# A change to a kernel

A Trainium2 kernel in raw Bass. Each change is traced through the code before it is run; then its result is given, and at the end why.

## The inputs

From the reference program:

~~~python
D_MODEL = 1024
BATCH = 1
SEQ = 256
DEPTH = 2
CHUNK = 64
N_MIXERS = 2
N_A_LAYERS = (DEPTH + 1) // 2
N_B_LAYERS = DEPTH // 2
EPS = 1e-6
RET_HEADS = 4
RET_QK_DIM = D_MODEL // RET_HEADS
RET_V_DIM = 2 * RET_QK_DIM
RET_V_WIDTH = RET_HEADS * RET_V_DIM
RET_IN_WIDTH = 2 * D_MODEL + 2 * RET_V_WIDTH
ROPE_BASE = 10000.0
SGU_BLOCK = 128
SGU_GROUPS = 8
SGU_FFN = 6 * D_MODEL
SGU_HALF = SGU_FFN // 2
SGU_GROUP_DIM = SGU_HALF // SGU_GROUPS
PEER_HEADS = 8
PEER_NKEYS = 128
PEER_EXPERTS = PEER_NKEYS * PEER_NKEYS
PEER_KEY_DIM = 256
PEER_HALF = PEER_KEY_DIM // 2
PEER_TOPK = 16
PEER_TOKEN_BLOCK = 128
DEPTH_2 = 1
MEM_LEN = 256
ATT_WIDTH = D_MODEL // 2
HEAD_DIM = 64
N_ATT_HEADS = ATT_WIDTH // HEAD_DIM
CONV_WIDTH = D_MODEL - ATT_WIDTH
CONV_K = 3
DILATED_PATTERNS = ((128, 1), (512, 4), (2048, 16))
N_MEM_HEADS = 4
MEM_HEAD_DIM = D_MODEL // N_MEM_HEADS
D_FF = 4 * D_MODEL
NORM_EPS = 1e-6
NEG_INF = -1e30
IN_COLS = 3 * ATT_WIDTH + 3 * CONV_WIDTH
def setup_inputs(seed=0):
    out = dict(first_inputs(seed))
    for name, value in second_inputs(seed + 1).items():
        if name != "x":
            out[name + "_2"] = value
    return out
def setup_inputs(seed=0):
    import zlib
    import numpy as np
    out = dict(_drawn_inputs(seed))
    spreads = {}
    factors = {'sgu_b_in': 4.619,
     'sgu_ln_g': 4.043,
     'sgu_ln_b': 7.774,
     'g_mix_2': 3.757,
     'g_attn_out_2': 8.0,
     'g_conv_out_2': 8.0,
     'g_xattn_2': 8.0,
     'g_mem_2': 8.0,
     'g_mlp_2': 4.993,
     'g_final_2': 2.736}
    for name, (base, spread) in spreads.items():
        noise = np.random.default_rng([zlib.crc32(name.encode()), seed]).standard_normal(out[name].shape)
        drawn = base * np.exp(spread * noise) if base else spread * noise
        out[name] = __import__('jax').numpy.asarray(drawn.astype(out[name].dtype))
    for name, factor in factors.items():
        out[name] = (out[name] * factor).astype(out[name].dtype)
    return out
~~~

## The kernel

This version passes the check below. Parts that the changes do not touch are left out, as marked.

~~~python
import collections
from contextlib import ExitStack
import numpy as np
import concourse.bass as bass
from concourse import mybir
F32 = mybir.dt.float32
F32R = mybir.dt.float32r
BF16 = mybir.dt.bfloat16
I32 = mybir.dt.int32
U32 = mybir.dt.uint32
ALU = mybir.AluOpType
ACT = mybir.ActivationFunctionType
AX_X = mybir.AxisListType.X
P = 128
D = 1024
S = 256
# ... lines 17 to 68 left out
def matrices(w):
    out = [(("ret_in",), w["ret_w_in"][0], 8, range(12)), (("ret_out",), w["ret_w_out"][0], 16, range(2)),
            (("query", 0), w["peer_w_query"][0], 8, range(4)),
            (("sgu_v",), w["sgu_w_in"][0], 8, range(6, 12)), (("sgu_u",), w["sgu_w_in"][0], 8, range(6)),
            (("sgu_out",), w["sgu_w_out"][0], 24, range(2)),
# ... lines 74 to 83 left out
    at, before, held = [], [], {}
# ... lines 85 to 98 left out
STAGED = (6 * [[("arena", 20480), ("arena", 21504), ("mod", 4), ("mod", 5)]])[2:] + 2 * [[("arena", 20480), ("arena", 21504), ("arena", 17920), ("arena", 18944)]] \
    + 2 * [[("arena", 24576), ("mod", 4), ("mod", 5)]] + [[("arena", 24576), ("mod", 5)], [("arena", 21504), ("arena", 22528), ("arena", 23552)]]
SUMMED = [0, 1, 2, 3, 4, 5, 3, 3, 4, 5]
def ada_places():
    place, before, held = [], [], {}
# ... lines 104 to 116 left out
def sums_in_order():
    out = [("ret_in", c) for c in range(11)] + [("ret_y", 0), ("ret_y", 1), ("ret_in", 11), ("ret_y", 2), ("ret_y", 3)] + [("ret_out", c) for c in range(2)]
    out += [("query", 0, c) for c in range(4)] + [("peer", 0, t) for t in range(TT)]
    out += [("sgu_v", c) for c in range(6)] + [("sgu_u", c) for c in range(6)] + [("sgu_out", c) for c in range(2)]
# ... lines 121 to 126 left out
def small_in_order():
    def turned(n):
        return [("hT", n, t, g) for t, g in (sorted(ALL, key=lambda p: p[1]) if n in BY_HALVES else ALL)]
    def mods(*vs):
        return [("mod", v, half) for v in vs for half in range(2)]
# ... lines 132 to 149 left out
def two_blocks(nc, w, out):
    MATS = matrices(w)
    blocks, first_block_of = [], {}
    for name, ap, kt, ns in MATS:
        inner = len(ns) if name == ("w_out",) else 1
        for n in ns:
            first_block_of[name + (n,)] = len(blocks) + (n if inner > 1 else ns.index(n) * (kt // BK))
# ... lines 157 to 169 left out
    def block_of(mat, n, step):
        return first_block_of[mat + (n,)] + step * (2 if mat == ("w_out",) else 1)
# ... lines 172 to 179 left out
    kv_first = first_block_of[("mem_kv", 0)]
    query_first = [first_block_of[("query", l, 0)] for l in range(2)]
    paired = {i for l in range(2) for i in range(query_first[l] + 4, query_first[l] + 10)} | set(range(kv_first, kv_first + 10))
    high_at = [i % 2 if i in paired else i % RH for i in range(limit)]
    early = {query_first[l] + 4 + e: R + e for l in range(2) for e in range(2)}
# ... lines 185 to 194 left out
    ADA_AT, ADA_BEFORE = ada_places()
    with ExitStack() as ctx:
# ... lines 197 to 201 left out
        mod = sb("mod", [P, 2, 3, D])
# ... lines 203 to 233 left out
        ada_rows = {a: mod[:, a[1] // 3, a[1] % 3, :] if a[0] == "mod" else at(f"ada{a[1]}", a[1], D) for a in sorted(set(ADA_AT))}
# ... lines 235 to 251 left out
        p_h = nc.alloc_sbuf_tensor_at("p_h", [P, TT, D], F32, offset=gain_base)[:]
# ... lines 253 to 288 left out
        final_gain, mix_gain, x_gain, f_gain, out_gain = gain[:, 0, :], mod[:, 1, 1, :], gain[:, 1, :], gain[:, 0, :], gain[:, 1, :]
# ... lines 290 to 310 left out
        ada_used, bias_zero = sem("ada_used"), sem("bias_zero")
# ... lines 312 to 316 left out
        keys_in = sem("keys_in")
# ... lines 318 to 375 left out
        for a in ADA_AT:
            ada_loads[a] += 1
            ada_landed.append((ada_in[a], 16 * ada_loads[a]))
        def summed(v):
            return mod[:, SUMMED[v - 2] // 3, SUMMED[v - 2] % 3, :]
# ... lines 381 to 384 left out
        for after, count in zip((25, 25, 26, 27, 28, 29), RET_LATER):
            taken_after += count * [after]
        assert len(taken_after) == 6 * KD
        for c in range(12):
            taken_after += [first_block_of[("sgu_v", 6)] + 2 + 2 * c + n for n in range(2)]
        taken_after += [first_block_of[("sgu_out", 0)] + 3] + [first_block_of[("sgu_out", 1)] + n for n in (2, 2, 2, 3, 4, 5, 5)]
        loaded_after = collections.defaultdict(list)
        for j in range(len(ADA_AT)):
            ahead = 3 if j < 6 * KD else 2
            start = R - 1 if j < 6 * KD else first_block_of[("sgu_v", 6)] + 3
            last_of_product = first_block_of[("sgu_out", 1)] + 5 if j - 6 * KD in (28, 29) else 0
            loaded_after[max(start, last_of_product, taken_after[j - ahead] + 2 if j >= ahead else 0)].append(j)
        behind_rows = {first_block_of[("sgu_v", 6)] + 2: TT * PICKS, first_block_of[("w_in", 2)] + 2: 2 * TT * PICKS}
        def load_ada(eng, j):
            (l, part), k, old = MODS[2 + j // KD], j % KD, ADA_BEFORE[j]
            if old is not None:
                eng.wait_ge(ada_used, old + (1 if old % KD == KD - 1 else 2))
            if j == 0:
                eng.wait_ge(first_used, KD + 1)
            if ADA_AT[j] == ("arena", 21504) and j // KD == 9:
                eng.wait_ge(v_ready, TT)
            if ADA_AT[j] == ("arena", 17920) and old is None:
                eng.wait_ge(scores_ready, RET_HEADS)
            eng.dma_start(ada_rows[ADA_AT[j]], w["ada_w"][l, k * P:(k + 1) * P, part * D:(part + 1) * D]).then_inc(ada_landed[j][0], 16)
        def mod_of(v):
            l, part = MODS[v]
            return mod[:, part // 3, part % 3, :]
# ... lines 412 to 417 left out
        def wait_mod(eng, v):
            for half in range(2):
                eng.wait_ge(*taken_small(("mod", v, half)))
# ... lines 421 to 425 left out
        def _(sp):
# ... lines 427 to 432 left out
            for i in range(limit):
                if raw_before[i] is not None:
                    wait_block_free(sp, raw_before[i])
                if i in early:
                    l = query_first.index(i - 4 - early[i] + R)
                    if early[i] == R:
                        sp.wait_ge(sum_ready, SUM[("sgu_out", 1) if l else ("ret_out", 1)] + 1)
# ... lines 440 to 453 left out
        def _(pool):
# ... lines 455 to 499 left out
            def load_gain_and_bias(v):
# ... lines 501 to 506 left out
                if v > 2:
                    pool.wait_ge(ada_used, KD * (v - 3) + 1)
# ... lines 509 to 538 left out
        def _(pe):
# ... lines 540 to 584 left out
            def columns_product(name, mat, n, rhs, kt=KD, before=None, parts=None, during=None, tiles=range(4)):
# ... lines 586 to 589 left out
                for kb in parts:
                    if before:
                        before(kb)
                    i = first_block_of[mat + (n,)] + kb
# ... lines 594 to 606 left out
            def first_columns_product():
# ... lines 608 to 610 left out
                for kb in range(2):
                    i = first_block_of[name] + kb
# ... lines 613 to 628 left out
            def sum_mod(v):
                pe.wait_ge(ada_used, (v - 1) * KD)
                rows = summed(v)
                for half in range(2):
                    name = ("mod", v, half)
# ... lines 634 to 753 left out
            def peer(l):
                n = 1 + 2 * l
                turn_rows(n, p_h, (0,))
                first = first_block_of[("query", l, 0)]
# ... lines 758 to 810 left out
                turn_rows(n, p_h, (1,))
# ... lines 812 to 829 left out
                def between(s):
# ... lines 831 to 845 left out
                    if s == TURN_AT:
                        if l == 1:
                            pe.wait_ge(kv_ready, 4)
                        turn_rows(2 if l == 0 else 5, p_h if l == 0 else b_h, (0,))
# ... lines 850 to 883 left out
            def memory_block(c, kb):
# ... lines 885 to 890 left out
                high, low = split(first_block_of[("mem_kv", c)] + kb)
# ... lines 892 to 907 left out
            def sgu():
                turn_rows(2, p_h, (1,))
# ... lines 910 to 936 left out
                rows_product(("sgu_out", 0), ("sgu_out",), 0, s_us, CU, mix_next)
                rows_product(("sgu_out", 1), ("sgu_out",), 1, s_us, CU, lambda kb: sum_mod(10) if kb == 2 else None, apart=2)
# ... lines 939 to 1098 left out
        def _(dve):
# ... lines 1100 to 1122 left out
            def adas(count):
                for j in range(ada_done[0], ada_done[0] + count):
                    v, k = 2 + j // KD, j % KD
                    rows = ada_rows[ADA_AT[j]]
# ... lines 1127 to 1129 left out
                    if j:
                        dve.wait_ge(ada_used, j)
                    if k == KD - 1 and v > 7:
                        dve.wait_ge(small_ready, SMALL[("mod", v - 1, 1)] + 1)
                    did(V.scalar_tensor_tensor(out=summed(v) if k == KD - 1 else rows, in0=rows, scalar=col[:, k:k + 1], in1=ada_rows[ADA_AT[j - 1]] if k else bias_row,
                                               op0=ALU.mult, op1=ALU.add), ada_used, j + 1)
# ... lines 1136 to 1147 left out
            def scale_row(v):
                scaled[0] += 1
                dve.wait_ge(mod_gain_in, 16 * scaled[0])
                for half in range(2):
                    name, part = ("mod", v, half), slice(half * 512, (half + 1) * 512)
# ... lines 1153 to 1188 left out
            def first_half_scaled(h, scale):
                dve.sem_inc(x_half, 1)
                did(V.tensor_tensor(h[:, :, 0:512], x[:, :, 0:512], bc(scale[:, 0:512].unsqueeze(1), [P, TT, 512]), ALU.mult))
            def wait_tile(name, t):
                if t == 0:
                    dve.wait_ge(half_ready, {("ret_out", 1): 1, ("sgu_out", 1): 2, ("down", 1): 3}[name])
# ... lines 1195 to 1312 left out
            def retention():
# ... lines 1314 to 1357 left out
                first = first_block_of[("ret_out", 0)]
# ... lines 1359 to 1368 left out
                lows(first_block_of[("ret_out", 1)] + 2)
                add_product(("ret_out", 0), 0, r_tmp[:, :, :], mod[:, 0, 2, :])
                lows(first_block_of[("ret_out", 1)] + 3)
                scale_row(MOD[0, 4])
                first_half_scaled(p_h, mod[:, 1, 1, :])
                last_product_and_norm(1, ("ret_out", 1), r_tmp, mod[:, 0, 2, :], p_h, mod[:, 1, 1, :], mod[:, 1, 0, :], MOD[0, 3])
# ... lines 1375 to 1433 left out
            def choose_first(l):
# ... lines 1435 to 1475 left out
                lows(query_first[l] + 3)
# ... lines 1477 to 1487 left out
            def dot(l, s):
# ... lines 1489 to 1491 left out
                V.tensor_tensor_reduce(out=u, in0=u, in1=p_h[:, s // PICKS, :], scale=1.0, scalar=0.0, op0=ALU.mult, op1=ALU.add,
                                       accum_out=p_dot[:, n % DOTS:n % DOTS + 1]).then_inc(dot_ready, 1)
            def peer(l):
                first = query_first[l]
# ... lines 1496 to 1538 left out
            def begin_exit(l, t):
                add_last_experts(l) if t else add_experts(l, t)
                dve.sem_inc(x_ready, 1)
                if l == 0:
                    wait_mod(dve, MOD[1, 1])
                    did(V.tensor_tensor(p_h[:, t, :], x[:, t, :], mod[:, 0, 1, :], ALU.mult))
# ... lines 1545 to 1558 left out
            def end_exit(l, t):
                if l == 0:
                    wait_mod(dve, MOD[1, 0])
                    finish_tile(2, t, p_h, mod[:, 0, 0, :])
# ... lines 1563 to 1571 left out
            def add_last_experts(l):
                name = ("peer", l, 1)
                for g in range(2):
# ... lines 1575 to 1578 left out
                    did(V.tensor_tensor(p_tmp[:, half(g)], sum_of(name)[:, g, :], mod[:, 1, 2, half(g)], ALU.mult),
                        *(taken_sum(name) if g else (dve_step, None)))
                    settle()
                    did(V.tensor_tensor(x[:, 1, half(g)], x[:, 1, half(g)], p_tmp[:, half(g)], ALU.add), *((dve_step, None) if g else (x_exit, l + 1)))
                    settle()
            def add_experts(l, t):
                name = ("peer", l, t)
                dve.wait_ge(sum_ready, SUM[name] + 1)
                did(V.tensor_tensor(p_tmp.rearrange("p (a b) -> p a b", b=512), sum_of(name)[:, :, :],
                                    mod[:, 1, 2, :].rearrange("p (a b) -> p a b", b=512), ALU.mult), *taken_sum(name))
                settle()
                did(V.tensor_tensor(x[:, t, :], x[:, t, :], p_tmp, ALU.add))
                settle()
            def us_low(b):
                high = s_us[0][:, 2 * b:2 * b + 2, :].rearrange("p f (t i) -> p t f i", i=P)
                us = s_t[:, 4 + 2 * (b % 2):6 + 2 * (b % 2), :].rearrange("p f (t i) -> p t f i", i=P)
                low_of(s_us[1][:, :, 2 * b:2 * b + 2, :], high, us, signal=(us_done, b + 1))
            def sgu():
                did(V.memset(bias_row, 0.0), bias_zero, 2)
                def v_stats(c):
                    dve.wait_ge(v_gelu, c + 1)
                    for t in range(TT):
                        did(V.bn_stats(s_stats[:, t, c, :], s_v[:, t, c * BN:(c + 1) * BN]))
                for c in range(6):
                    name = ("sgu_v", c)
                    lows_and_adas(first_block_of[("sgu_v", 6 + c)] + 2, (1, 1))
                    if c == 0:
                        dve.wait_ge(sgu_in, 16 * 2)
                    dve.wait_ge(sum_ready, SUM[name] + 1)
                    vc = s_v[:, :, c * BN:(c + 1) * BN]
                    did(V.tensor_tensor(vc, sum_of(name)[:, :, :], bc(s_vbias[:, c * BN:(c + 1) * BN].unsqueeze(1), [P, TT, BN]), ALU.add),
                        *taken_sum(name))
                    settle()
                    dve.sem_inc(v_raw, 1)
                    if c:
                        v_stats(c - 1)
                for c in range(6):
                    lows_and_adas(first_block_of[("sgu_u", c)] + 2, (1, 1) if c < 5 else (1,))
                    if c == 0:
                        v_stats(5)
                        settle()
                        for t in range(TT):
                            did(V.bn_aggr(s_mean[:, t, :], s_stats[:, t].rearrange("p a b -> p (a b)")))
                        settle()
                        did(V.tensor_scalar(ms[:], s_mean[:, :, 1], 1.0, EPS, ALU.mult, ALU.add), v_ms, 1)
                        dve.wait_ge(ln_in, 16 * 2)
                    if c == 2:
                        dve.wait_ge(v_root, 1)
                        did(V.reciprocal(rstd[:], root[:]))
                        settle()
                    if c < 4:
                        t = c % 2
                        centre = c < 2
                        did(V.scalar_tensor_tensor(out=s_v[:, t, :], in0=s_v[:, t, :], scalar=s_mean[:, t, 0:1] if centre else rstd[:, t:t + 1],
                                                   in1=s_lng if centre else s_lnb, op0=ALU.subtract if centre else ALU.mult,
                                                   op1=ALU.mult if centre else ALU.add), *((v_gained, t + 1) if centre else (v_ready, t + 1)))
                for b in range(CU // 2):
                    name = ("mixed", b)
                    dve.wait_ge(small_ready, SMALL[name] + 1)
                    for q in range(2):
                        g = (2 * b + q) // (CU // GROUPS)
                        did(V.tensor_tensor(s_t[:, 2 * (b % 2) + q, :].rearrange("p (t i) -> p t i", i=P),
                                            small_of(name)[:, q * S:(q + 1) * S].rearrange("p (t i) -> p t i", i=P),
                                            bc(s_bs[:, g, :].unsqueeze(1), [P, TT, P]), ALU.add),
                            *((dve_step, None) if q == 0 else taken_small(name)))
                    settle()
                    if b % 2 == 0:
                        dve.wait_ge(*taken_sum(("sgu_u", b // 2)))
                    us = s_t[:, 4 + 2 * (b % 2):6 + 2 * (b % 2), :]
                    did(V.tensor_tensor(us, s_u[:, 2 * b:2 * b + 2, :], s_t[:, 2 * (b % 2):2 * (b % 2) + 2, :], ALU.mult), us_ready, b + 1)
                    if b % 2:
                        us_low(b - 1)
                        us_low(b)
                        lows(first_block_of[("sgu_out", 0)] + (b + 1) // 2)
                        if b in (1, 5):
                            adas(1)
                wait_mod(dve, MOD[1, 2])
                tmp = s_vbias[:, 0:1024].rearrange("p (a b) -> p a b", b=512)
                lows(block_after(("sgu_out",), 0))
                add_product(("sgu_out", 0), 0, tmp, mod[:, 0, 2, :])
# ... lines 1659 to 1667 stand in the diff
                    name, stat = ("att", b), b_stat[:, b % 2]
                    dve.wait_ge(sum_ready, SUM[name] + 1)
                    if b >= 2:
                        dve.wait_ge(small_ready, SMALL[("attT", 2 * (b - 2) + 1)] + 1)
                    for t in range(TT):
                        part, keys = slice(t * P, t * P + (t + 1) * P), (t + 1) * P
                        did(V.tensor_tensor(b_e[:, b % 2, :, part], sum_of(name)[:, :, t * S:t * S + keys],
                                            bc(b_mask[:, part].unsqueeze(1), [P, 2, keys]), ALU.add), *(taken_sum(name) if t else (dve_step, None)))
                    settle()
                    for t in range(TT):
                        did(V.tensor_reduce(stat[:, 0, 2 * t:2 * t + 2], b_e[:, b % 2, :, t * P:t * P + (t + 1) * P], AX_X, ALU.max))
                    settle()
                    did(V.tensor_scalar(stat[:, 1, :], stat[:, 0, :], -(HD ** -0.5), None, ALU.mult), smax_ready, b + 1)
                def att_sum(b):
                    stat = b_stat[:, b % 2]
                    dve.wait_ge(e_ready, 4 * (b + 1))
                    did(V.reciprocal(stat[:, 3, :], stat[:, 2, :]))
                    settle()
                def att_take(b):
                    name, split_heads = ("atto", b), dict(t=TT, j=2)
                    dve.wait_ge(small_ready, SMALL[name] + 1)
                    did(V.tensor_tensor(b_att[:, :, b * P:(b + 1) * P].rearrange("p t (j e) -> p t j e", j=2),
                                        small_of(name)[:, 0:2 * P].rearrange("p (t j e) -> p t j e", **split_heads),
                                        bc(b_stat[:, b % 2, 3, :].rearrange("p (t j) -> p t j", **split_heads).unsqueeze(3), [P, TT, 2, HD]), ALU.mult),
                        *taken_small(name))
                    settle()
                out_first = first_block_of[("w_out", 0)]
                for c in (2, 0, 1):
                    lows(block_after(("w_in",), c))
                did(V.memset(b_uT[:, :, 0:2], 0.0))
                dve.wait_ge(hyb_in, 16 * 2)
                att_max(0)
                att_max(1)
                lows(block_after(("w_in",), 4) - 1)
                att_sum(0)
                att_max(2)
                lows(block_after(("w_in",), 4))
                att_take(0)
                att_sum(1)
                att_max(3)
                lows(block_after(("w_in",), 5) - 1)
                att_take(1)
                att_sum(2)
                lows(block_after(("w_in",), 5))
                att_take(2)
                name = ("w_in", 5)
                dve.wait_ge(sum_ready, SUM[name] + 1)
                dve.wait_ge(*taken_sum(("w_in", 4)))
                did(V.tensor_tensor(b_uT[:, :, 2:258], sum_of(name)[:, :, :].rearrange("p a (b t) -> p (a b) t", t=S), b_cgT, ALU.mult),
                    *taken_sum(name))
                settle()
                dve.sem_inc(conv_in_ready, 1)
                att_sum(3)
                lows(out_first)
                att_take(3)
                dve.sem_inc(att_ready, 1)
                dve.wait_ge(att_sq, 1)
                did(V.tensor_scalar(ms[:], hs[:, 0:2], 1.0 / 512, EPS, ALU.mult, ALU.add))
                settle()
                dve.sem_inc(cms_ready, 1)
                dve.wait_ge(croot_ready, 1)
                did(V.reciprocal(rstd[:], root[:]))
                settle()
                for t in range(TT):
                    did(V.scalar_tensor_tensor(out=b_att[:, t, :], in0=b_att[:, t, :], scalar=rstd[:, t:t + 1], in1=b_ga,
                                               op0=ALU.mult, op1=ALU.mult), arow_ready, t + 1)
                for t in range(TT):
                    name = ("att_rows", t)
                    low_of(b_mT[1][:, 0:4, t * P:(t + 1) * P], b_mT[0][:, 0:4, t * P:(t + 1) * P],
                           small_of(name)[:, :].rearrange("p (k t) -> p k t", t=P), name)
                name = ("w_in", 3)
                dve.wait_ge(sum_ready, SUM[name] + 1)
                dve.wait_ge(pool_step, 6)
                did(V.tensor_tensor(b_cv, b_cv, sum_of(name)[:, :, :].rearrange("p a (b t) -> p (a b) t", t=S), ALU.mult), *taken_sum(name))
                settle()
                lows(out_first + 2)
                name = ("conv_sq",)
                dve.wait_ge(small_ready, SMALL[name] + 1)
                did(V.tensor_scalar(b_rs, small_of(name)[:, 0:S], 1.0 / 512, EPS, ALU.mult, ALU.add), *taken_small(name))
                settle()
# ... lines 1748 to 1810 left out
            def mlp():
# ... lines 1812 to 1834 left out
                first_half_scaled(f_out, out_gain)
# ... lines 1836 to 1861 left out
        def _(act):
# ... lines 1863 to 1865 left out
            def highs(upto):
                while split_blocks[0] <= upto:
                    i = split_blocks[0]
                    if high_before[i] is not None:
                        wait_block_free(act, high_before[i])
                    act.wait_ge(w_in[raw_at[i]], 16 * raw_count[i])
                    did(A.activation(ring_high[:, high_at[i]], raws[raw_at[i]], ACT.Copy), w_high, i + 1)
                    split_blocks[0] += 1
# ... lines 1874 to 1890 left out
            def first_half_root(n):
                root_table()
                act.wait_ge(x_half, HALF_OF[n])
                for t in range(TT):
                    square(x[:, t, 0:512], ss[:, t:t + 1])
                did(A.activation(part[:], ss[:], ACT.Identity, scale=1.0 / D, bias=eps[:, 0:1]))
                settle()
# ... lines 1898 to 1914 left out
                settle()
                last_half_root(n, 1)
                settle()
            def final_tile_square(t):
                one = slice(t, t + 1)
                act.wait_ge(final_rows, t + 1)
                did(A.activation(junk[:], b_h[:, t, :], ACT.Square, accum_out=ss_last[:, one]), final_sq, t + 1)
            def final_tile_root(t):
                one = slice(t, t + 1)
                root_table()
                act.wait_ge(final_ms, t + 1)
                did(A.activation(root[:, one], ms[:, one], ACT.Sqrt, scale=1.0 / D, bias=eps[:, 0:1]), final_root, t + 1)
            def take_hT(n, groups=ALL):
                for t, g in groups:
                    name = ("hT", n, t, g)
                    act.wait_ge(small_ready, SMALL[name] + 1)
                    high_of(hT_high[:, 4 * g:4 * g + 4, t * P:(t + 1) * P],
                            small_of(name)[:, :].rearrange("p (k t) -> p k t", t=P))
            def take_first_tile(n):
                for g in range(2):
                    name = ("hT", n, 0, g)
                    take_small(name, p_hT[:, 4 * g:4 * g + 4, :], small_of(name)[:, :].rearrange("p (k t) -> p k t", t=P))
            def take_small(name, dst, src):
                act.wait_ge(small_ready, SMALL[name] + 1)
                did(A.activation(dst, src, ACT.Copy), *taken_small(name))
            def take_sum(name, dst, func=ACT.Copy):
                act.wait_ge(sum_ready, SUM[name] + 1)
                did(A.activation(dst, sum_of(name)[:, :, :], func), *taken_sum(name))
            def columns(t):
                return t.rearrange("p (a b) t -> p a (b t)", b=2)
            def take_mod(v):
                for half in range(2):
                    name = ("mod", v, half)
                    take_small(name, mod_of(v)[:, half * 512:(half + 1) * 512], small_of(name)[:, :])
            def retention():
                for c in range(4):
                    highs(block_after(("ret_in",), c))
                    if c == 0:
                        act.wait_ge(rope_ang, 1)
                        did(A.activation(r_sin, r_ang, ACT.Sin), rope_raw, 1)
                        did(A.activation(r_cos, r_ang, ACT.Sin, scale=0.5), rope_raw, 2)
                        act.dma_start(r_decay, w["decay"].rearrange("h p i -> p h i")).then_inc(decay_in, 16)
                for c in range(4):
                    highs(block_after(("ret_in",), 4 + c))
                    take_sum(("ret_in", 4 + c), r_v[:, :, c * 512:(c + 1) * 512])
                def yg_high(h):
                    for b in (2 * h, 2 * h + 1):
                        act.wait_ge(small_ready, SMALL[("ygT", b)] + 1)
                        high_of(r_ygT[0][:, 2 * b:2 * b + 2, :].rearrange("p f t -> p (f t)"), small_of(("ygT", b))[:, :])
                def head_root(h):
                    hm = hp[h % 2]
                    act.wait_ge(sum_ready, SUM[("ret_y", h)] + 1)
                    if h >= 2:
                        act.wait_ge(y_ms, h - 1)
                    for t in range(TT):
                        did(A.activation(junk[:, 0:512], sum_of(("ret_y", h))[:, t, :], ACT.Square, accum_out=hm[:, t:t + 1]),
                            y_sq, 2 * h + t + 1)
                        settle()
                    act.wait_ge(y_ms, h + 1)
                    if h >= 2:
                        act.wait_ge(yg_ready, h - 1)
                    did(A.activation(hm[:, 4:6], hm[:, 2:4], ACT.Sqrt), y_root, h + 1)
                first = first_block_of[("ret_out", 0)]
                for c in range(4):
                    if c == 3:
                        root_table()
                        head_root(0)
                        head_root(1)
                        take_mod(4)
                        highs(first)
                        yg_high(0)
                    highs(block_after(("ret_in",), 8 + c))
                    take_sum(("ret_in", 8 + c), r_g[:, :, c * 512:(c + 1) * 512], ACT.Silu)
                root_table()
                head_root(2)
                head_root(3)
                yg_high(1)
                highs(first + 2)
                yg_high(2)
                highs(first + 3)
# ... lines 1995 to 2003 stand in the diff
                high_of(hT_high[:, :, 0:P], p_hT)
            def load_keys(l):
                act.dma_start(p_keysT, w["keys_turned"][l]).then_inc(keys_in, 16)
            def peer(l):
                n = 1 + 2 * l
                def exponentials(i):
                    act.wait_ge(best_ready, l * UNITS + i + 1)
                    did(A.activation(p_e, p_d, ACT.Exp), exp_ready, l * UNITS + i + 1)
                def take_query(c):
                    take_sum(("query", l, c), columns(p_qT[:, c % 2]))
                def take_scores(c):
                    for t in range(TT):
                        name = ("scores", l, c, t)
                        heads = slice(0 if c or t else S, 512)
                        take_small(name, p_s[:, c, t, heads], small_of(name)[:, heads])
                first = query_first[l]
                act.wait_ge(head_ready, l + 1)
                did(A.activation(p_qT[:, 0, 0:2, 0:P], sum_of(("query", l, 1))[:, 0, 0:S].rearrange("p (a t) -> p a t", t=P), ACT.Copy), head_taken, l + 1)
                assert raised[0] == highs_before[n]
                take_hT(n, ((1, 0), (1, 1)))
                act.wait_ge(first_found, l + 1)
                did(A.activation(p_s[:, 0, 0, 0:S], sum_of(("query", l, 1))[:, 1, 0:S], ACT.Copy), first_copied, l + 1)
                highs(first + 3)
                act.wait_ge(query_head, l + 1)
                did(A.activation(p_qT[:, 0, 0:2, :].rearrange("p a t -> p (a t)"), sum_of(("query", l, 0))[:, 0, :], ACT.Copy))
                act.wait_ge(sum_ready, SUM[("query", l, 0)] + 1)
                did(A.activation(p_qT[:, 0, 2:4, :].rearrange("p a t -> p (a t)"), sum_of(("query", l, 0))[:, 1, :], ACT.Copy),
                    *taken_sum(("query", l, 0)))
                highs(first + 4)
                take_scores(0)
                exponentials(0)
                highs(first + 5)
                for i in range(UNITS):
                    if l == 1 and i - KV_UNIT in (2, 4, 6, 8):
                        c = (i - KV_UNIT) // 2 - 1
                        act.wait_ge(kv_ready, c + 1)
                        dst = columns(m_kT[:, 4 * c:4 * c + 4, :]) if c < 2 else m_v[:, :, (c - 2) * 512:(c - 1) * 512]
                        did(A.activation(dst, pair[kv_pair][:, :, :], ACT.Copy), kv_taken, c + 1)
                    for k in range(TOPK):
                        s = i * TOPK + k
                        n = l * TT * PICKS + s
                        act.wait_ge(dot_ready, n + 1)
                        d = n % DOTS
                        did(A.activation(p_act[:, d:d + 1], p_dot[:, d:d + 1], ACT.Gelu_apprx_tanh))
                        settle()
                        if s == 0:
                            act.wait_ge(gate_ready, l + 1)
                        did(A.activation(p_w[:, d:d + 1], p_act[:, d:d + 1], ACT.Copy, scale=p_gate[:, s % PICKS:s % PICKS + 1]))
                        settle()
                        if n >= DIAGS:
                            act.wait_ge(uv_used, n - DIAGS + 1)
                        did(A.activation(p_diag[:, n % DIAGS, :], ident[:], ACT.Copy, scale=p_w[:, d:d + 1]), diag_ready, n + 1)
                        if k == (6 if i == 0 else 4) and i + 1 < UNITS:
                            exponentials(i + 1)
                        if s in HIGH_AT:
                            highs(first + HIGH_AT[s])
                        if l == 1 and s == MEM_NORM_AT:
                            norm_root(6, m_h)
                        for c in TAKE_AT:
                            if s == TAKE_AT[c]:
                                take_query(c)
                            if s == TAKE_AT[c] + 3:
                                take_scores(c)
                        if s == TAKE_AT[3] + 6:
                            take_mod(7 + 4 * l)
                        if l == 0 and s - 2 in SUM_AT:
                            take_mod(SUM_AT[s - 2])
                        if l == 1 and k == 10 and KV_UNIT <= i < KV_UNIT + 8:
                            highs(kv_first + i - KV_UNIT + 2)
                        if l == 1 and s - 2 in MEM_AT:
                            t = MEM_AT.index(s - 2)
                            take_hT(6, ((t, 0), (t, 1)))
                        if s == EXIT_AT:
                            tile_root(2 if l == 0 else 5, 0)
                            if l == 1:
                                final_tile_square(0)
                        if s == ROOT_AT and l == 1:
                            final_tile_root(0)
                        if s == TURN_AT + 4:
                            take_hT(2 if l == 0 else 5, ((0, 0), (0, 1)))
                last_tile_root(l)
                if l == 1:
                    final_tile_square(1)
                    final_tile_root(1)
                take_hT(2 if l == 0 else 5, ((1, 0), (1, 1)))
                act.wait_ge(uv_used, TT * PICKS * (l + 1))
            def sgu():
                for c in range(6):
                    highs(block_after(("sgu_v",), 6 + c))
                    act.wait_ge(v_raw, c + 1)
                    vc = s_v[:, :, c * BN:(c + 1) * BN]
                    did(A.activation(vc, vc, ACT.Gelu_apprx_tanh), v_gelu, c + 1)
                take_mod(8)
                for c in range(6):
                    name = ("sgu_u", c)
                    highs(block_after(("sgu_u",), c) - (c == 5))
                    if c == 3:
                        take_mod(9)
                    act.wait_ge(sum_ready, SUM[name] + 1)
                    if c == 3:
                        act.wait_ge(v_gained, TT)
                    for q in range(4):
                        f = 4 * c + q
                        did(A.activation(s_u[:, f, :], sum_of(name)[:, q // 2, q % 2 * S:(q % 2 + 1) * S], ACT.Gelu_apprx_tanh,
                                         bias=col[:, 8 + f:9 + f]), *((act_step, None) if q < 3 else taken_sum(name)))
                    settle()
                    if c == 0:
                        act.wait_ge(v_ms, 1)
                        did(A.activation(root[:], ms[:], ACT.Sqrt), v_root, 1)
                for b in range(CU // 2):
                    if b and b % 2 == 0:
                        highs(first_block_of[("sgu_out", 0)] + b // 2 + 1)
                    act.wait_ge(us_ready, b + 1)
                    high_of(s_us[0][:, 2 * b:2 * b + 2, :], s_t[:, 4 + 2 * (b % 2):6 + 2 * (b % 2), :])
# ... lines 2118 to 2125 stand in the diff
                take_first_tile(3)
                last_half_root(3, 1)
                high_of(hT_high[:, :, 0:P], p_hT)
            def hybrid():
                def exponentials(b):
                    act.wait_ge(smax_ready, b + 1)
                    stat = b_stat[:, b % 2]
                    for t in range(TT):
                        for j in range(2):
                            i = 2 * t + j
                            did(A.activation(b_e[:, b % 2, j, t * P:t * P + (t + 1) * P], b_e[:, b % 2, j, t * P:t * P + (t + 1) * P], ACT.Exp,
                                             bias=stat[:, 1, i:i + 1], scale=HD ** -0.5, accum_out=stat[:, 2, i:i + 1]), e_ready, 4 * b + i + 1)
                def take_turned(b):
                    for j in range(2):
                        name = ("attT", 2 * b + j)
                        take_small(name, b_pT[b % 2][:, j, :], small_of(name)[:, 0:384])
                out_first = first_block_of[("w_out", 0)]
                for c, dst in ((2, b_v), (0, columns(b_qT)), (1, columns(b_kT))):
                    highs(block_after(("w_in",), c))
                    take_sum(("w_in", c), dst)
                exponentials(0)
                highs(block_after(("w_in",), 4) - 1)
                exponentials(1)
                take_turned(0)
                highs(block_after(("w_in",), 4))
                take_sum(("w_in", 4), columns(b_cgT))
                exponentials(2)
                highs(block_after(("w_in",), 5) - 1)
                take_turned(1)
                exponentials(3)
                highs(block_after(("w_in",), 5))
                take_turned(2)
                highs(out_first)
                take_turned(3)
                act.wait_ge(conv_in_ready, 1)
                for tap, dst in ((1, b_sq), (2, b_tap)):
                    for q in range(4):
                        did(A.activation(dst[:, q, :], b_uT[:, q, tap:tap + S], ACT.Copy,
                                         scale=col[:, 36 + 4 * tap + q:37 + 4 * tap + q]), tap_ready, 4 * (tap - 1) + q + 1)
                act.wait_ge(att_ready, 1)
                for t in range(TT):
                    did(A.activation(junk[:, t * 512:(t + 1) * 512], b_att[:, t, :], ACT.Square, accum_out=hs[:, t:t + 1]))
                settle()
                act.sem_inc(att_sq, 1)
                act.wait_ge(cms_ready, 1)
                did(A.activation(root[:], ms[:], ACT.Sqrt), croot_ready, 1)
                highs(out_first + 1)
                for t in range(TT):
                    act.wait_ge(small_ready, SMALL[("att_rows", t)] + 1)
                    high_of(b_mT[0][:, 0:4, t * P:(t + 1) * P], small_of(("att_rows", t))[:, :].rearrange("p (k t) -> p k t", t=P))
                act.wait_ge(*taken_sum(("w_in", 3)))
                did(A.activation(b_sq, b_cv, ACT.Square), sq_ready, 1)
                highs(out_first + 2)
                act.wait_ge(cms_ready, 2)
                did(A.activation(b_rs, b_rs, ACT.Sqrt), croot_ready, 2)
                act.wait_ge(mcv_ready, 1)
                high_of(b_mT[0][:, 4:8, :], b_cvn)
                highs(out_first + 5)
                take_hT(7, ((0, 0), (1, 0)))
            def memory():
                take_hT(7, ((0, 1), (1, 1)))
                def queries(c):
                    take_sum(("q_mem", c), columns(n_qT[:, 4 * c:4 * c + 4, :]))
                def exponentials(h):
                    act.wait_ge(smax_ready, ATT_PAIRS + h + 1)
                    if h >= 2:
                        act.wait_ge(*taken_small(("mattT", h - 2)))
                    for t in range(TT):
                        did(A.activation(n_p[:, h % 2, t, :], sum_of(("matt", h))[:, t, 0:S], ACT.Exp, bias=hp[h % 2][:, 2 + t:3 + t],
                                         scale=rstd[:, t:t + 1], accum_out=hp[h % 2][:, 4 + t:5 + t]), e_ready, 2 * (HEADS + h) + t + 1)
                def turned_and_out(h):
                    for g in (h, h + 1):
                        take_small(("mattT", g), n_pT[:, g % 2, :, :].rearrange("p m t -> p (m t)"), small_of(("mattT", g))[:, :])
                    for g in (h, h + 1):
                        act.wait_ge(small_ready, SMALL[("matto", g)] + 1)
                        high_of(n_oT[0][:, 2 * g:2 * g + 2, :].rearrange("p e t -> p (e t)"), small_of(("matto", g))[:, :])
                        if h == 0:
                            exponentials(g + 2)
                highs(block_after(("q_mem",), 0))
                norm_root(7, x)
# ... lines 2206 to 2208 left out
                highs(block_after(("q_mem",), 1))
# ... lines 2210 to 2212 left out
                highs(block_after(("o_mem",), 1))
                take_hT(8, ((0, 0), (1, 0)))
            def mlp():
                take_hT(8, ((0, 1), (1, 1)))
                for c in range(8):
                    name = ("up", c)
                    highs(block_after(("up",), c))
# ... lines 2220 to 2232 left out
                highs(block_after(("down",), 0))
                first_half_root(9)
                highs(block_after(("down",), 1))
# ... lines 2236 to 2254 left out
            highs(0)
            act.wait_ge(first_cols_ready, 1)
            for k in range(KD):
# ... lines 2258 to 2260 left out
                if k == BK - 1:
                    highs(1)
# ... lines 2263 to 2321 left out
~~~

## The check

Each version is built for the chip and then run in the instruction-level simulator with its race detector on. The run must end, and the outputs must be finite and agree with the reference within bounds. A version can fail by a data race, a semaphore race, a deadlock, NaN or inf, wrong values, a read of memory that it has not written, or a refusal by the build. The simulator fills memory that was never written with NaN and refuses most reads of bytes that still belong to an earlier tile.

## Change 1, to the kernel above

~~~diff
--- before.py
+++ after.py
@@ -1659,9 +1659,9 @@
                 lows(first_block_of[("sgu_out", 1)] + 2)
                 adas(1)
                 scale_row(MOD[1, 4])
+                first_half_scaled(p_h, mod[:, 1, 1, :])
                 adas(2)
                 lows_and_adas(first_block_of[("sgu_out", 1)] + 3, (1, 1, 2))
-                first_half_scaled(p_h, mod[:, 1, 1, :])
                 last_product_and_norm(3, ("sgu_out", 1), tmp, mod[:, 0, 2, :], p_h, mod[:, 1, 1, :], mod[:, 1, 0, :], MOD[1, 3])
             def hybrid():
                 def att_max(b):
@@ -1995,9 +1995,10 @@
                 yg_high(3)
                 highs(first + 4)
                 take_mod(5)
-                highs(query_first[0] + 1)
+                highs(query_first[0])
                 first_half_root(1)
                 load_keys(0)
+                highs(query_first[0] + 1)
                 last_half_root(1, 0)
                 take_first_tile(1)
                 last_half_root(1, 1)
@@ -2118,8 +2119,10 @@
                     if b == 1:
                         highs(first_block_of[("sgu_out", 0)] + 1)
                 highs(block_after(("sgu_out",), 0))
+                highs(first_block_of[("sgu_out", 1)] + 3)
+                first_half_root(3)
                 highs(query_first[1])
-                first_half_root(3)
+                act.wait_ge(ada_used, len(ADA_AT))
                 load_keys(1)
                 last_half_root(3, 0)
                 highs(query_first[1] + 1)
~~~

### Trace

1. The hunks, in order.
 - DVE `sgu`: `first_half_scaled(p_h, mod[:, 1, 1, :])` moves ahead of the last six adas. It touches p_h[:, :, 0:512], x, mod[:, 1, 1, :] and x_half.
 - ACT `retention`: `highs(query_first[0] + 1)` splits, its last block falling after `first_half_root(1)` and `load_keys(0)`. It touches ring_high, part, ss and p_keysT.
 - ACT `sgu`: `highs(sgu_out 1 + 3)` and `first_half_root(3)` come before `highs(query_first[1])`. A wait on ada_used at `len(ADA_AT)` precedes `load_keys(1)`.

2. Is mod[:, 1, 1, :] ready at the moved multiply? `SUMMED[8]` is 4, so `summed(10)` is this row. Its last partial is j = 71, read by PE in `sum_mod(10)` after `wait_ge(ada_used, 72)`. `scale_row(MOD[1, 4])` precedes the multiply as it did. Its inner lines are left out, but retention calls `scale_row` and then `first_half_scaled` with nothing between, the same adjacency.

3. Do the moved-over adas write that row? The sgu counts are 12 in the v loop, 11 in the u loop and 2 at b = 1 and 5, so j = 48..72 are done before the tail. `adas(1)` is j = 73. The six left are 74..79, all v = 11. Their staging list is arena 21504, 22528, 23552, and j = 79 writes `summed(11)`, SUMMED[9] = 5, mod[:, 1, 2, :]. None is row 4. `bias_row` is read only at k = 0, and j = 72 is past.

4. Could p_h be a place those adas use? p_h sits at `gain_base` and takes 2*1024*4 = 8192 bytes, while the staging rows are arena offsets. The offsets of `gain_base` and the arena are left out. The gain row that `scale_row` needs is consumed before the multiply, as in retention.

5. x_half now comes earlier. Is x's first half final? `add_product(("sgu_out", 0), ...)` precedes the lows, the ada and `scale_row`. The remaining adas do not touch x. ACT squares x[:, t, 0:512] while DVE only reads it, until `last_product_and_norm` takes the second half.

6. Can ACT stall the chain that feeds x_half? ACT raises highs to sgu_out 1 + 3 and then waits. DVE needs `lows(+2)`, j = 73 and PE's `sum_mod(10)` at kb == 2. DVE reaches `scale_row` with lows at +2, before and after the change, so PE cannot need a higher low there. High +3 covers it. j = 73 is loaded after taken_after[71] + 2, which is sgu_out 0 + 3, early enough.

7. The later adas: j = 74 is loaded after sgu_out 0 + 5 and j = 75 after sgu_out 1 + 4. j = 76, 77 and 78 follow +5, and j = 79 follows taken_after[77] + 2 = +6, which is query_first[1] if that block follows six sgu_out blocks. DVE takes j = 79 after lows of +5. ACT, once released by x_half, raises highs through query_first[1] before its new wait, so nothing DVE or SP needs for block +6 sits behind that wait. j = 79 also waits for small_ready of mod 10, already produced. The count reaches 80 = len(ADA_AT). No cycle shows.

8. What did the old order guard at `load_keys(1)`? x_half was raised after all adas had been issued and after the `wait_ge(ada_used, j)` ahead of the last one, so the keys DMA followed the staging-row reads of every ada up to j = 78. That guarantee is lost from x_half, and `act.wait_ge(ada_used, len(ADA_AT))` restores it: DVE increments with each ada's own completion, chained by `wait_ge(ada_used, j)`. DVE is the only printed incrementer, so the value has one meaning.

9. Retention: `first_half_root(1)` waits for x_half, which needs lows to ret_out 1 + 3. Blocks there are 16/4 = 4, so highs through query_first[0] = +4 are enough. `load_keys(0)` no longer follows the wait for block query_first[0] + 1's ring slot. x_half still implies ret_out 0 was added, and r_ygT is read by ret_out 1 in both orders beyond that slot's wait. The address of p_keysT is left out, so an overlap with an early part of ret_out 1's operands cannot be tested.

10. `first_half_root(3)` writes ss and part, and `square` may write junk, beside the last adas. Retention uses the same junk while adas are in flight. Copy after Sqrt needs no other table: the Trainium skill, in "ScalarE: Activation LUTs", puts copy in every set. Highs end at query_first + 1 in both places, so `raised[0] == highs_before[n]` keeps its count.

11. Weighing: no printed line gives a fault. The riskiest new access is the keys DMA into bytes that may hold staged ada rows, and the wait at 80 closes it. The remaining risk lies in unseen addresses of p_keysT and junk. A pass is expected.

Verdict before the run: it passes the check (chance of passing: 82 in 100).

### Result

The version passed the check. It also gave the right result on a Trainium2 chip.

## Why change 1 passed

A near version failed with a data race:

~~~text
RaceCondition: Single-core race (core 0)
WRITE(p_keysT_91) without proper synchronization with prior op READ(ada21504_63) which is DVE instruction #1390, but this WRITE is only synchronized with DVE instructions through #1386. The current op is SDMA packets on HWDGE queue of Activation (qActDynamicHW) engines 0,1,2,3,4,5,6,7,8,9,10,11,12,13,14,15 (#3 on engine 0).
[cut]
~~~

From that version to this one:

~~~diff
--- before.py
+++ after.py
@@ -2123,4 +2123,5 @@
                 first_half_root(3)
                 highs(query_first[1])
+                act.wait_ge(ada_used, len(ADA_AT))
                 load_keys(1)
                 last_half_root(3, 0)
~~~

The easiest place to break was `load_keys(1)`. Before the change, ACT passed `first_half_root`'s `act.wait_ge(x_half, HALF_OF[n])` only after DVE had issued all the adas. Now `first_half_scaled`, which opens with `dve.sem_inc(x_half, 1)`, stands ahead of the last six, j = 74 to 79. Their staging list is `[("arena", 21504), ("arena", 22528), ("arena", 23552)]`, so x_half no longer says that those rows have been read.

The near version lacked only `act.wait_ge(ada_used, len(ADA_AT))`. Its message names exactly this pair: the keys DMA writes p_keysT while DVE #1390 reads ada21504, and the write is ordered only through #1386. So p_keysT overlaps that staging row.

`len(ADA_AT)` is 10 × 8 = 80. Each ada raises ada_used on its own completion, and `dve.wait_ge(ada_used, j)` chains them, so 80 means that all the reads are over.

The rule comes from the code and the message: a DMA that overwrites bytes last read by another engine must wait on a signal that follows that read. The new wait does not deadlock, because `highs(query_first[1])` precedes it and the last ada load stands at that block.

The trace in hindsight. Step 8 decided it: it saw that the early x_half drops the ordering of the keys DMA behind the ada reads, and that the wait at 80 restores it. The near version's race bears this out. Recounted: 12 + 11 + 2 adas give j = 48 to 72, 73 is next and six remain; j = 79 loads at sgu_out 1 + 6. One reason in step 10 does not hold on the printed lines: `highs` advances `split_blocks[0]` and w_high, not `raised[0]`, so where the highs end says nothing about `raised[0] == highs_before[n]`. What the diff shows is that no `high_of` or `take_hT` call is moved, added or removed. Steps 4, 9 and 10 rest partly on left-out lines: the offset of `gain_base`, the address of p_keysT, and the scratch used by `square`. The message settles that p_keysT overlaps ada21504. The pass shows no race in the simulator from the earlier `load_keys(0)` or from the scratch writes, and the chip run gave the right result.

To carry over. When a semaphore increment moves ahead of reads that it used to follow, list each DMA issued behind a wait on it and check that each still waits for the last reader of the bytes it overwrites, aliased staging rows included.
